# A change to a kernel

A Trainium2 kernel in raw Bass. Each change is traced through the code before it is run; then its result is given, and at the end why.

## The inputs

From the reference program:

~~~python
D_MODEL = 1024
BATCH = 1
SEQ = 256
DEPTH = 2
CHUNK = 64
Q_BLOCK = 128
EPS = 1e-6
NEG_INF = -1e30
GM_WIDTH = 512
GM_GROUPS = 4
GM_CH = GM_WIDTH // GM_GROUPS
GM_SPAN = 128
MLA_HEADS = 4
MLA_Q_RANK = 256
MLA_KV_RANK = 128
MLA_NOPE = 128
MLA_ROPE = 64
MLA_V = 128
ROPE_THETA = 10000.0
DIFF_HEADS = 4
DIFF_HEAD = 64
DIFF_V = 2 * DIFF_HEAD
REL_BUCKETS = 32
REL_MAX_DIST = 128
N_BRANCH = 3
BRANCH_WIDTH = 512
FFN_DENSE = 2816
N_EXPERTS = 8
TOP_K = 2
FFN_EXPERT = 3584
N_DENSE = (DEPTH + 1) // 2
N_MOE = DEPTH // 2
A_COLS = 2 * GM_WIDTH
C_Q_COLS = DIFF_HEADS * 2 * DIFF_HEAD
C_K_COLS = DIFF_HEADS * 2 * DIFF_HEAD
C_V_COLS = DIFF_HEADS * DIFF_V
IN_SIZES = (A_COLS, MLA_Q_RANK, MLA_KV_RANK, MLA_ROPE, C_Q_COLS, C_K_COLS, C_V_COLS)
IN_SPLITS = tuple(int(v) for v in np.cumsum(IN_SIZES)[:-1])
IN_WIDTH = int(sum(IN_SIZES))
kernel_name = 'hybrid_gmlp_mla_diffattn_moe_encoder'
~~~

The reference program's inputs, by name, type and shape:

~~~text
x: float32 [1, 256, 1024]
g_mix: float32 [2, 1024]
w_in: float32 [2, 1024, 3008]
gm_ln_g: float32 [2, 512]
gm_ln_b: float32 [2, 512]
gm_w_s: float32 [2, 4, 128, 128]
gm_b_s: float32 [2, 4, 128]
mla_g_cq: float32 [2, 256]
mla_g_ckv: float32 [2, 128]
mla_w_uq: float32 [2, 256, 768]
mla_w_ukv: float32 [2, 128, 1024]
diff_lq1: float32 [2, 64]
diff_lk1: float32 [2, 64]
diff_lq2: float32 [2, 64]
diff_lk2: float32 [2, 64]
diff_g_sub: float32 [2, 128]
rel_bias: float32 [32, 4]
w_gate: float32 [2, 3, 1024, 1024]
b_gate: float32 [2, 3, 1024]
w_branch: float32 [2, 3, 512, 1024]
w_o: float32 [2, 1024, 1024]
g_ffn: float32 [2, 1024]
ffn_w1: float32 [1, 1024, 2816]
ffn_w3: float32 [1, 1024, 2816]
ffn_w2: float32 [1, 2816, 1024]
moe_router: float32 [1, 1024, 8]
moe_w1: float32 [1, 8, 1024, 3584]
moe_w3: float32 [1, 8, 1024, 3584]
moe_w2: float32 [1, 8, 3584, 1024]
g_final: float32 [1024]
~~~

## The kernel

This version passes the check below. Parts that the changes do not touch are left out, as marked.

~~~python
import math
from contextlib import ExitStack
import concourse.bass as bass
from concourse import mybir
F32 = mybir.dt.float32
F32R = mybir.dt.float32r
I32 = mybir.dt.int32
ALU = mybir.AluOpType
ACT = mybir.ActivationFunctionType
AX = mybir.AxisListType
P = 128
TOKENS, D, DEPTH = 256, 1024, 2
NB = TOKENS // P
KD = D // P
# ... lines 15 to 17 left out
HEADS = 4
GM = 512
QR, KVR, NOPE, ROPE, VD = 256, 128, 128, 64, 128
HD = 64
QC = NOPE + ROPE
CW = QR + KVR + ROPE
FD, FE, NE = 2816, 3584, 8
# ... lines 25 to 28 left out
SLOT = P
EXTRA = 2 * TOKENS // (SLOT + 1)
SLOTS = NE + EXTRA
# ... lines 32 to 37 stand in the diff
    return min(PAIR, FE - PAIR * p)
def pair_units(p):
    return pair_width(p) // 256
ORDER = [(p, m, q) for p, m in ((0, 0), (0, 1), (1, 0), (1, 1), (0, 2), (2, 0), (2, 1), (1, 2), (3, 0), (3, 1), (2, 2), (3, 2))
         for q in range(pair_units(p))]
UNITS = len(ORDER)
assert UNITS == 42 and pair_width(PAIRS - 1) == 512
def unit_end(p, m):
    return max(n for n, (p2, m2, _) in enumerate(ORDER) if (p2, m2) == (p, m))
TURNS = [10, 10, 19, 19, 31, 31, 37]
TAKEN = [14, 14, 23, 23, 35, 35, 40]
GATHERED = 31
HE_TAKEN = [39, 40]
GATES_TURNED = 27
HE = 2 * PAIRS - 1
RING, EHI, EHI_WORK = 14, 4, 3
EARLY = 2
HI_OF = [n % 4 if n < 36 else (n - 36) % 3 for n in range(UNITS)]
# ... lines 56 to 63 left out
R_FFN = R_MIX + DEPTH * KD
# ... lines 65 to 68 left out
ROWS = R_BS + DEPTH * 4
G_ROUTE = R_FFN + KD
T_ID = 0
T_TRI = T_ID + P
T_IOTA = T_TRI + P
T_LOW = T_IOTA + SLOT
T_THR = T_LOW + NE * NE
T_EID = T_THR + NM
# ... lines 77 to 80 left out
T_W = T_SIN + NB * ROPE // 2
MIX_UNITS = 34
G_DQ, G_DK, G_C, G_DV, G_V, G_U = range(6)
G_GATES = [6, 7, 8, 9, 10, 13]
G_BRS = [11, 12, 14, 15, 16, 17]
# ... lines 86 to 88 left out
RAW, HI = 4, 3
# ... lines 90 to 95 left out
    first = sum(1 if i in G_BRS else 2 for i in range(g))
# ... lines 97 to 109 left out
USES = (
# ... lines 111 to 114 left out
    at = [k for k, _ in USES].index(key)
# ... lines 116 to 119 left out
def encoder(nc, ins, out):
    ctx = ExitStack()
    with ctx:
        arena_bytes = 212480
        base = -(-nc.sbuf_base // 512) * 512
        ctx.enter_context(nc.sbuf_tensor("arena", [P, arena_bytes // 4], F32))
        def at(name, offset, shape, dtype=F32):
            size = 4
            for n in shape[1:]:
                size *= n
            assert offset + size <= arena_bytes, name
            return nc.alloc_sbuf_tensor_at(name, shape, dtype, offset=base + offset)
        place = [0]
        def keep(name, shape, dtype=F32):
            size = 4
            for n in shape[1:]:
                size *= n
            t = at(name, place[0], shape, dtype)
            place[0] += -(-size // 32) * 32
            return t
        X = keep("X", [P, NB, D])
        over_xn = place[0]
# ... lines 142 to 146 left out
        over_mask = place[0]
        bmask = keep("bmask", [P, HEADS, SCORE])
        mmask = keep("mmask", [P, SCORE])
        tab = keep("tab", [P, T_W])
        pcol = keep("pcol", [P, ROWS])
# ... lines 152 to 165 left out
        work = place[0]
        def w(name, offset, shape, dtype=F32):
# ... lines 168 to 184 left out
        zeros = w("zeros", o, [P, D])
# ... lines 186 to 234 left out
        E_GATES, E_MERGED = 7, 3
# ... lines 236 to 239 left out
        eraw = [w(f"eraw{i}", a, [P, 2048]) for i, a in enumerate(at_unit)]
# ... lines 241 to 245 left out
        Gg = w("Gg", o + 9216, [P, NB, SLOT])
        GT = w("GT", o + 10240, [SLOT, NB, P])
        o += 11264
        ysb = at("ysb", over_h + 8192, [SLOT, D])
# ... lines 250 to 255 stand in the diff
        lgT = keep("lgT", [NE, TOKENS])
        lg = keep("lg", [P, NB, NE])
        pair = keep("pair", [P, NB, NE * NE])
        pair2 = keep("pair2", [P, NB, NE * NE])
# ... lines 260 to 266 left out
        qS = keep("qS", [P, NB, SLOTS + 1])
        gS = keep("gS", [P, NB, SLOTS + 1])
        need = keep("need", [P, NM])
        idx = keep("idx", [P, NM])
        mm = keep("mm", [P, NM, NM])
        pick = keep("pick", [P, EXTRA, NM])
# ... lines 273 to 280 stand in the diff
        ealo = keep("ealo", [P, 8, SLOT], F32R)
        mark = keep("mark", [P, 1])
        counts = keep("counts", [P, NE])
        shift = keep("shift", [P, NE])
        row0 = keep("row0", [P, NE])
        over = keep("over", [P, NB, NE])
        placed = keep("placed", [P, NB, NE])
        mine_t = keep("mine_t", [P, 4, NB, NE])
        is_last = keep("is_last", [P, SLOTS])
# ... lines 290 to 293 left out
        big = [ctx.enter_context(nc.psum_tensor(f"big{i}", [P, 2, 512], F32)) for i in range(2)]
        small = ctx.enter_context(nc.psum_tensor("small", [P, 4, 512], F32))
        def sem(name):
            return ctx.enter_context(nc.semaphore(name))
# ... lines 298 to 377 left out
        counts_read = sem("counts_read")
# ... lines 379 to 386 left out
        routed = sem("routed")
        eraw_in = [sem(f"eraw_in{i}") for i in range(RING)]
        ehi_ready = sem("ehi_ready")
        elo_ready = sem("elo_ready")
        eunit_done = sem("eunit_done")
        g_ready = sem("g_ready")
        zero_ready = sem("zero_ready")
        zeroed = sem("zeroed")
        rows_ready = sem("rows_ready")
# ... lines 396 to 401 stand in the diff
        early_added = sem("early_added")
        gg_ready = sem("gg_ready")
        gather_done = sem("gather_done")
        he_ready = sem("he_ready")
        sil_done = sem("sil_done")
        act_done = sem("act_done")
        ahi_ready = sem("ahi_ready")
        alo_ready = sem("alo_ready")
        hid_turned = sem("hid_turned")
        hehi_ready = sem("hehi_ready")
        gt_done = sem("gt_done")
        gt_ready = sem("gt_ready")
        y_ready = sem("y_ready")
        y_first = sem("y_first")
# ... lines 416 to 418 left out
        out_done = sem("out_done")
        skew = nc.dram_tensor("skew", [P, HEADS * (2 * TOKENS - 1)], F32, kind="Internal")
# ... lines 421 to 427 stand in the diff
            j = group_units(g).index(u)
            if g < 6:
                c0 = (DQ0, DK0, C0, DV0, V0, U0)[g]
                cols = CW if g == G_C else 512
                src = w_in[l, 512 * j:512 * j + 512, c0:c0 + cols]
            elif g in G_GATES:
                n, half = divmod(G_GATES.index(g), 2)
                src = w_gate[l, n, 512 * j:512 * j + 512, 512 * half:512 * half + 512]
            elif g in G_BRS:
                n, half = divmod(G_BRS.index(g), 2)
                src = w_branch[l, n, :, 512 * half:512 * half + 512]
            else:
                half = g - G_O
                src = w_o[l, 512 * j:512 * j + 512, 512 * half:512 * half + 512]
# ... lines 442 to 444 left out
        def ffn_unit(f, m):
            wd = ffn_width(f)
            if m < 4:
                src = ins["ffn_w1" if m < 2 else "ffn_w3"]
                src = src[0, 512 * (m % 2):512 * (m % 2) + 512, 512 * f:512 * f + wd]
            else:
                src = ins["ffn_w2"][0, 512 * f:512 * f + wd, 512 * (m - 4):512 * (m - 4) + 512]
# ... lines 452 to 461 left out
        def unit_view(t, n):
            p, m, _ = ORDER[n]
            return t[:, :].rearrange("p (k n) -> p k n", n=pair_width(p) if m < 2 else D)
        def hidden_tiles(p):
# ... lines 466 to 471 stand in the diff
            hi, lo = hidden_tiles(p)
            return hi[:, part, :], lo[:, part, :]
        def turn_bank(t):
            return 3 if t % 2 or t == HE - 1 else 2
# ... lines 476 to 479 left out
        def bc(ap, axis, shape):
            return ap.unsqueeze(axis).to_broadcast(shape)
        block = ctx.enter_context(nc.Block())
        @block.sync
        def _(sp):
            for b in range(NB):
                sp.dma_start(X[:, b, :], ins["x"][0, b * P:(b + 1) * P, :]).then_inc(x_in[b], 16)
            for u in range(NU):
                src, kt, cols = units[u]
# ... lines 489 to 497 left out
            def expert_unit(e, n):
                p, m, q = ORDER[n]
                if m < 2:
                    rows = D // pair_units(p)
                    src = ins[("moe_w1", "moe_w3")[m]][0, bass.ds(e, 1), rows * q:rows * q + rows,
                                                       PAIR * p:PAIR * p + pair_width(p)]
                else:
                    r = PAIR * p + 256 * q
                    src = ins["moe_w2"][0, bass.ds(e, 1), r:r + 256, :]
                return src.rearrange("e (k p) n -> p (e k) n", p=P)
            def load_expert(s, e, first=False):
                for n in range(UNITS):
                    if not first or n >= RING:
                        sp.wait_ge(eunit_done, UNITS * s + (n - RING + 1))
                    elif n == 0:
                        sp.wait_ge(merged_ready, 4 * DEPTH)
                    elif n == E_GATES:
                        sp.wait_ge(freed[3], nth_use((DEPTH - 1, "MT3"))[1])
                    elif n == E_GATES + E_MERGED:
# ... lines 517 to 530 stand in the diff
            sp.wait_ge(out_done, 16 * 2 * NB)
        @block.gpsimd
        def _(pool):
# ... lines 534 to 556 left out
            for i, name in enumerate(("diff_lq1", "diff_lk1", "diff_lq2", "diff_lk2")):
                src = ins[name].rearrange("(a l) d -> a (l d)", a=1).to_broadcast([P, DEPTH * HD])
# ... lines 559 to 568 left out
            for b, (c, keys) in enumerate(((0, P), (P, TOKENS))):
                src = bass.AP(skew, TOKENS - 1 - b * P, [[skew_row - 1, P], [width, HEADS], [1, keys]])
                pool.dma_start(bmask[:, :, c:c + keys], src).then_inc(bias_in, 16)
            gate_bias(0)
            pool.wait_ge(x_ready, 4)
            pool.memset(zeros[:, :], 0.0).then_inc(zero_ready, 1)
            pool.wait_ge(zero_ready, 1)
            for s in range(SLOTS + 1):
                pool.wait_ge(unit_done, MIX_UNITS + 6 + 3 * s // 2)
                pool.dma_start(xs_all[SLOT * s:SLOT * s + SLOT, :], zeros[:, :]).then_inc(zeroed, 16)
# ... lines 579 to 585 stand in the diff
            pool.wait_ge(freed[3], nth_use((DEPTH - 1, "MT3"))[1])
            row = ins["g_final"].rearrange("(a d) -> a d", a=1).to_broadcast([P, D])
            pool.dma_start(gfin[:, :], row).then_inc(fin_in, 16)
# ... lines 589 to 591 left out
            for c in range(2):
                for b in range(NB):
                    pool.indirect_dma_start(xs_all[:, :], bass.IndirectOffsetOnAxis(ap=rowi[:, c, b:b + 1], axis=0),
# ... lines 595 to 606 stand in the diff
                slot_in(s + 1)
# ... lines 608 to 614 stand in the diff
            for i in range(2 * NB):
                c, b = divmod(i, NB)
                if i:
                    pool.wait_ge(early_added, i)
                pool.indirect_dma_start(ysb[:, :], None, y_all[:, :],
                                        bass.IndirectOffsetOnAxis(ap=rowi[:, c, b:b + 1], axis=0)).then_inc(early_in, 16)
                pool.wait_ge(early_in, 16 * (i + 1))
                pool.tensor_scalar(ysb[:, :], ysb[:, :], chosen[:, 2 + c, b:b + 1], None, ALU.mult).then_inc(early_scaled, 1)
                pool.wait_ge(early_scaled, i + 1)
                pool.tensor_tensor(X[:, b, :], X[:, b, :], ysb[:, :], ALU.add).then_inc(early_added, 1)
# ... lines 625 to 633 left out
        def first_place(k):
            t = (small[:, 3, :], small[:, 2, :], small[:, 1, :], big[1][:, 0, :])[k // 2]
# ... lines 636 to 641 stand in the diff
        def _(act):
            split = [0]
            def split_to(n):
                while split[0] <= min(n, NU - 1):
                    u = split[0]
                    _, kt, cols = units[u]
                    act.wait_ge(raw_in[u % RAW], 16 * (u // RAW + 1))
                    if u >= HI:
                        act.wait_ge(unit_done, u - HI + 1)
                    act.activation(whi[u % HI][:, 0:kt, 0:cols], raw[u % RAW][:, 0:kt, 0:cols],
                                   ACT.Copy).then_inc(hi_ready, 1)
                    split[0] += 1
            def turned_hi(n, gain, half):
                for k in range(4 * half, 4 * half + 4):
                    act.wait_ge(norm_turned, 4 * n + k // 2 + 1)
                    act.activation(hhi[:, k, :], norm_place(n, k), ACT.Copy,
                                   scale=pcol[:, gain + k:gain + k + 1]).then_inc(norm_hi, 1)
# ... lines 659 to 825 left out
            def unit_hi(s, n):
                act.wait_ge(eraw_in[n % RING], 16 * (UNITS // RING * s + n // RING + 1))
                if not (isinstance(s, int) and s == 0 and n < EHI):
                    act.wait_ge(eunit_done, UNITS * s + hi_before(n))
                act.activation(ehi[HI_OF[n]][:, :], eraw[n % RING][:, :], ACT.Copy).then_inc(ehi_ready, 1)
            def gathered(s, i):
                act.wait_ge(gather_done, 2 * (s - 1) + i + 1)
                for k in range(4):
                    c = G_ROUTE + 4 * i + k
                    a = act.activation(hehi[:, 4 * i + k, :], gather_place(i, k), ACT.Copy, scale=pcol[:, c:c + 1])
                a.then_inc(hehi_ready, 1)
            def outputs(s, last_one=False):
                if last_one:
                    act.wait_ge(y_first, s + 1)
                    act.activation(ysb[:, 0:512], small[0:SLOT, 0, :], ACT.Copy).then_inc(y_half, 1)
                act.wait_ge(eunit_done, UNITS * s + UNITS)
                if last_one:
                    act.activation(ysb[:, 512:1024], small[0:SLOT, 1, :], ACT.Copy).then_inc(y_half, 1)
# ... lines 844 to 850 stand in the diff
                for n in range(UNITS):
                    if first and n == EHI - 1:
                        act.wait_ge(logits_done, 1)
                    if first and n == EARLY:
# ... lines 855 to 863 left out
                    if n == 3 and not first:
                        act.wait_ge(y_out, 16 * s)
                        outputs(s - 1)
                    for p in range(PAIRS):
# ... lines 868 to 874 stand in the diff
                        if n == TAKEN[t]:
                            if first and t == HE - 1:
                                act.wait_ge(scattered, 16 * 2 * NB)
                            turned(s, t)
                    if n == GATES_TURNED + 2 and first:
# ... lines 880 to 886 stand in the diff
            unit_hi(0, 0)
            act.activation(warm[:, 3:4], eps[:, :], ACT.Sqrt)
# ... lines 889 to 894 left out
            def tokens_taken(b):
                act.wait_ge(norm_turned, 12 + 2 * b + 1)
                for k in range(4):
                    act.activation(hT[:, k, P * b:P * b + P], turned_place(b, k), ACT.Copy,
                                   scale=pcol[:, G_ROUTE + k:G_ROUTE + k + 1]).then_inc(xt_act, 1)
# ... lines 900 to 904 left out
            act.activation(nsd[:, 3, :], nvar[:, 3, :], ACT.Sqrt, scale=1.0 / D, bias=eps[:, :]).then_inc(sd_ready, 1)
# ... lines 906 to 908 left out
            for b in range(NB):
                act.activation(xn[:, b, :], X[:, b, :], ACT.Copy, scale=nrs[:, 3, b:b + 1]).then_inc(xn_ready[b], 1)
            for k in range(KD):
                act.wait_ge(first_gather, k // 2 + 1)
                a = act.activation(hehi[:, k, :], first_place(k), ACT.Copy, scale=pcol[:, G_ROUTE + k:G_ROUTE + k + 1])
# ... lines 914 to 922 stand in the diff
            act.activation(warm[:, 4:5], eps[:, :], ACT.Sqrt)
            def last_scale(b):
                act.wait_ge(var_ready, 4 + b + 1)
                act.activation(nsd[:, 4, b:b + 1], nvar[:, 4, b:b + 1], ACT.Sqrt, scale=1.0 / D,
# ... lines 927 to 941 left out
        def _(dve):
            steps = [0]
            def own(ins):
                steps[0] += 1
                ins.then_inc(dve_step, 1)
                dve.wait_ge(dve_step, steps[0])
# ... lines 948 to 1014 left out
            def diff_scores(l, j):
                for i in range(4 * j, 4 * j + 4):
                    bank = wait_filled(l, f"D{i}")
# ... lines 1018 to 1021 left out
                dve.wait_ge(freed[3], nth_use((l, f"D{4 * j + 3}"))[1])
                m = st[:, 10 + j, :].rearrange("p (i b) -> p i b", b=2)
# ... lines 1024 to 1030 stand in the diff
                n, half = divmod(i, 2)
                dve.wait_ge(unit_done, group_end(l, G_GATES[i]))
                dve.wait_ge(gbias_in[i % 3], 16 * (2 * l + i // 3 + 1))
# ... lines 1034 to 1037 left out
            def mixer(l):
                u0 = l * LAYER0_UNITS
                norm(2 * l, R_MIX + KD * l, u0)
                if l == 0:
                    split_to(0)
                    dve.wait_ge(bias_made, 1)
                    dve.tensor_copy(tv[:, :], big[1][0:HEADS, 0, 0:2 * TOKENS - 1]).then_inc(bias_taken, 1)
# ... lines 1045 to 1237 left out
                split_to(u0 + MIX_UNITS)
                if l:
# ... lines 1240 to 1245 stand in the diff
                    else:
                        dve.wait_ge(unit_done, group_end(l, g))
                    part = X[:, b, 512 * (g - G_O):512 * (g - G_O) + 512]
                    dve.tensor_tensor(part, part, big[g % 2][:, b, :], ALU.add).then_inc(x_ready, 1)
# ... lines 1250 to 1324 left out
            dve.tensor_scalar(sel[:, :, :], rank[:, :, :], 2.0, None, ALU.is_lt).then_inc(sel_ready, 1)
# ... lines 1326 to 1329 left out
            places = small[:, 1, 0:NB * NE].rearrange("p (b e) -> p b e", b=NB)
            own(dve.scalar_tensor_tensor(pos[:, :, :], places, 1.0, sel[:, :, :], ALU.add, ALU.mult))
            own(dve.tensor_scalar(qS[:, :, 0:NE], pos[:, :, :], -1.0, None, ALU.add))
            iota = tab[:, T_IOTA:T_IOTA + SLOT]
            def picked():
                for b in range(NB):
# ... lines 1336 to 1342 stand in the diff
                own(dve.tensor_reduce(in_last[:, :, :], of_last[:, :, :, :], AX.X, ALU.add))
                for b in range(NB):
                    i = dve.tensor_scalar(Gg[:, b, :], iota, in_last[:, 0, b:b + 1], in_last[:, 1, b:b + 1],
# ... lines 1346 to 1352 stand in the diff
                                                 hehi[:, 4 * i + k, :].bitcast(F32), ALU.mult, ALU.subtract)
                d.then_inc(he_ready, 1)
            def gate_values():
# ... lines 1356 to 1358 left out
                own(dve.tensor_reduce(lsum[:, :], ex[:, :, :], AX.X, ALU.add))
                own(dve.reciprocal(lrec[:, :], lsum[:, :]))
# ... lines 1361 to 1385 stand in the diff
                        i = dve.tensor_tensor(tmp2[:, j, b, :, :], pick[:, :, :], bc(part[:, b, :], 1, [P, EXTRA, NM]), ALU.mult)
# ... lines 1387 to 1399 stand in the diff
                own(dve.tensor_tensor(over[:, :, :], over[:, :, :], placed[:, :, :], ALU.add))
                for c in range(2):
                    dve.scalar_tensor_tensor(mine_t[:, c, :, :], rank[:, :, :], float(c), over[:, :, :],
# ... lines 1403 to 1410 left out
            dve.tensor_copy(counts[:, :], small[:, 0, 0:NE]).then_inc(counts_read, 1)
            unit_lo(0, 1)
            for k in range(KD):
                dve.wait_ge(first_hehi, k // 2 + 1)
                d = dve.scalar_tensor_tensor(helo[:, k, :], first_place(k), pcol[:, G_ROUTE + k:G_ROUTE + k + 1],
                                             hehi[:, k, :].bitcast(F32), ALU.mult, ALU.subtract)
# ... lines 1417 to 1423 stand in the diff
            def slot(s, first=False):
                for n in range(UNITS):
                    if not first or n >= EARLY:
                        unit_lo(s, n)
# ... lines 1428 to 1433 stand in the diff
                    if n == 21 and first:
                        extra_places()
                    if n == 25 and first:
                        gated()
                    for p in range(PAIRS):
                        if n == unit_end(p, 1) + 3:
                            dve.wait_ge(eunit_done, UNITS * s + unit_end(p, 1) + 1)
                            dve.wait_ge(sil_done, PAIRS * s + p + 1)
                            cols = slice(0, pair_width(p))
                            dve.tensor_tensor(hid[:, cols], hid[:, cols], flat2(big[1][0:SLOT, :, :])[:, cols],
                                              ALU.mult).then_inc(act_done, 1)
                    for t in range(HE):
# ... lines 1446 to 1456 stand in the diff
                dve.wait_ge(ss_ready, 4 + b + 1)
                dve.tensor_tensor(nvar[:, 4, b:b + 1], nss[:, 4, 0, b:b + 1], nss[:, 4, 1, b:b + 1],
                                  ALU.add).then_inc(var_ready, 1)
            for i in range(4):
# ... lines 1461 to 1463 left out
                dve.tensor_tensor(part, part, big[half][:, b, :], ALU.add).then_inc(spread_added, 1)
# ... lines 1465 to 1476 left out
        def _(pe):
# ... lines 1478 to 1563 left out
            def turn(o, src, n=P):
                return pe.transpose(o, src, ident[0:n, 0:n])
# ... lines 1566 to 1836 left out
            def slot(s, first=False):
                for n in range(UNITS):
                    p, m, q = ORDER[n]
                    tiles = unit_view(ehi[HI_OF[n]], n).shape[1]
                    if first and n < 4:
                        pe.wait_ge(first_he, n + 1)
                    elif not first and n in (0, 2):
                        pe.wait_ge(he_ready, 2 * (s - 1) + 1 + n // 2)
# ... lines 1845 to 1856 stand in the diff
                    xhi, xlo = (hehi, helo) if m < 2 else hidden_tiles(p)
                    first_t, last_t = (0, KD - 1) if m < 2 else (0 if p == 0 else -1, tiles * q + tiles - 1 if n == UNITS - 1 else -1)
                    def high(half, k):
                        t = tiles * q + k
                        cols = slice(512 * half, 512 * half + 512)
                        return with_high(out[0:SLOT, half, :], xhi[:, t, :], xlo[:, t, :], hi[:, k, cols], t == first_t)
                    def low(half, k):
                        t = tiles * q + k
                        cols = slice(512 * half, 512 * half + 512)
                        return with_low(out[0:SLOT, half, :], xhi[:, t, :], lo[:, k, cols], t == last_t)
                    if n == UNITS - 1:
# ... lines 1868 to 1874 stand in the diff
                        continue
# ... lines 1876 to 1882 stand in the diff
                    i.then_inc(eunit_done, 1)
                    if n == GATES_TURNED and first:
                        pe.wait_ge(gg_ready, 1)
                        pe.wait_ge(alo_ready, 4)
# ... lines 1887 to 1889 left out
                    for t in range(HE):
                        if n != TURNS[t]:
                            continue
                        pe.wait_ge(act_done, PAIRS * s + t // 2 + 1)
# ... lines 1894 to 1910 stand in the diff
                    i = pe.matmul(first_place(k), X[:, b, k * P:k * P + P], Gm[:, b, :], start=b == 0, stop=b == NB - 1)
# ... lines 1912 to 1920 stand in the diff
                for half in range(2):
                    pe.wait_ge(y_half, half + 1)
                    pe.matmul(big[half][:, b, :], GT[:, b, :], ysb[:, 512 * half:512 * half + 512],
# ... lines 1924 to 1953 left out
COLUMNS = ("g_mix", "g_ffn", "mla_g_cq", "mla_g_ckv", "diff_g_sub", "gm_b_s")
# ... lines 1955 to 1964 left out
    rows = np.concatenate([np.reshape(inputs[name], (-1, P)) for name in COLUMNS])
# ... lines 1966 to 1973 left out
~~~

## The check

Each version is built for the chip and then run in the instruction-level simulator with its race detector on. The run must end, and the outputs must be finite and agree with the reference within bounds. A version can fail by a data race, a semaphore race, a deadlock, NaN or inf, wrong values, a read of memory that it has not written, or a refusal by the build. The simulator fills memory that was never written with NaN and refuses most reads of bytes that still belong to an earlier tile.

## Change 1, to the kernel above

~~~diff
--- before.py
+++ after.py
@@ -32,6 +32,12 @@
 MORE = -(-TOKENS // SLOT) - 1
 NM = NE * MORE
 assert MORE == 1
+LIGHT, CAP = 3, 64
+RANKED = NE - 1
+def slot_row(s):
+    if isinstance(s, int) and s <= LIGHT:
+        return SLOT + CAP * (s - 1) if s else 0
+    return s * SLOT - CAP * LIGHT
 PAIRS = 4
 PAIR = 1024
 def pair_width(p):
@@ -250,6 +256,9 @@
         hid = at("hid", over_h + 12288, [SLOT, PAIR])
         eahi = at("eahi", over_mask, [P, 8, SLOT], F32R)
         xs = xn[:, 0, :]
+        he32 = at("he32", work + 8192 * (RAW + HI + E_GATES + E_MERGED), [P, KD, CAP])
+        ea32 = at("ea32", over_mask, [P, 8, CAP])
+        last32 = at("last32", over_xn + 4096, [P, 4, CAP])
         last_hi = at("last_hi", over_xn + 4096, [P, 4, SLOT], F32R)
         last_lo = at("last_lo", over_xn + 6144, [P, 4, SLOT], F32R)
         place[0] = work + o
@@ -273,8 +282,10 @@
         qm = keep("qm", [P, NB, NE])
         tmp = keep("tmp", [P, EXTRA, NM])
         tmp2 = keep("tmp2", [P, 2, NB, EXTRA, NM])
-        meta = keep("meta", [P, EXTRA + 2])
-        metai = keep("metai", [P, EXTRA + 2], I32)
+        meta = keep("meta", [P, SLOTS + 1])
+        metai = keep("metai", [P, SLOTS + 1], I32)
+        slot_of = keep("slot_of", [P, SLOTS])
+        room = keep("room", [P, NE])
         ones = keep("ones", [P, P])
         gfin = keep("gfin", [P, D])
         place[0] = -(-place[0] // 512) * 512
@@ -396,6 +407,9 @@
         scattered = sem("scattered")
         xs_in = sem("xs_in")
         y_out = sem("y_out")
+        y_left = sem("y_left")
+        light_turned = sem("light_turned")
+        light_taken = sem("light_taken")
         marked = sem("marked")
         early_in = sem("early_in")
         early_scaled = sem("early_scaled")
@@ -421,7 +435,7 @@
         skew_row = HEADS * (2 * TOKENS - 1)
         bias_line = nc.dram_tensor("bias_line", [HEADS, 2 * TOKENS - 1], F32, kind="Internal")
         xs_all = nc.dram_tensor("xs_all", [(SLOTS + 1) * SLOT, D], F32, kind="Internal")
-        y_all = nc.dram_tensor("y_all", [SLOTS * SLOT, D], F32, kind="Internal")
+        y_all = nc.dram_tensor("y_all", [slot_row(SLOTS), D], F32, kind="Internal")
         w_in, w_gate, w_branch, w_o = ins["w_in"], ins["w_gate"], ins["w_branch"], ins["w_o"]
         def mixer_unit(l, u):
             g = next(g for g in range(MIX_GROUPS) if u in group_units(g))
@@ -466,6 +480,10 @@
             if p == PAIRS - 1:
                 return last_hi[:, :, :], last_lo[:, :, :]
             return eahi[:, :, :], ealo[:, :, :]
+        def light_tiles(p):
+            return last32 if p == PAIRS - 1 else ea32
+        def light_width(p):
+            return pair_width(p) // 2
         def turn_tiles(t):
             p, half = divmod(t, 2)
             part = slice(4 * half, 4 * half + 4)
@@ -517,14 +535,11 @@
                         sp.wait_ge(unit_done, NU)
                     sp.dma_start(unit_view(eraw[n % RING], n), expert_unit(e, n)).then_inc(eraw_in[n % RING], 16)
             load_expert(0, 0, first=True)
-            with sp.Fori(1, NE) as s:
-                load_expert(s, s)
             sp.wait_ge(routed, 1)
-            last = sp.value_load(metai[0:1, EXTRA:EXTRA + 1], min_val=NE - 1, max_val=SLOTS - 1)
-            with sp.If(last > NE - 1):
-                with sp.Fori(NE, last + 1) as s:
-                    e = sp.value_load(metai[0:1, bass.ds(s - NE, 1)], min_val=0, max_val=NE - 1)
-                    load_expert(s, e)
+            last = sp.value_load(metai[0:1, SLOTS:SLOTS + 1], min_val=NE - 1, max_val=SLOTS - 1)
+            with sp.Fori(1, last + 1) as s:
+                e = sp.value_load(metai[0:1, bass.ds(s, 1)], min_val=0, max_val=NE - 1)
+                load_expert(s, e)
             for b in range(NB):
                 sp.wait_ge(x_ready, 12 + 2 * b + 2)
                 sp.dma_start(out[0, b * P:(b + 1) * P, 512:1024], xn[:, b, 512:1024]).then_inc(out_done, 16)
@@ -579,7 +594,7 @@
             for s in range(NE - 1, SLOTS):
                 pool.wait_ge(unit_done, MIX_UNITS + 6 + 3 * (s + SLOTS + 2 - NE) // 2)
                 done = y_out if s == NE - 1 else zeroed
-                pool.dma_start(y_all[SLOT * s:SLOT * s + SLOT, :], zeros[:, :]).then_inc(done, 16)
+                pool.dma_start(y_all[slot_row(s):slot_row(s) + SLOT, :], zeros[:, :]).then_inc(done, 16)
             pool.wait_ge(x_ready, 8)
             middle_weights(1)
             gate_bias(1)
@@ -595,12 +610,12 @@
                                             xn[:, b, :], None).then_inc(scattered, 16)
             pool.wait_ge(scattered, 16 * 2 * NB)
             def slot_in(s):
-                pool.dma_start(xs, xs_all[bass.ds(SLOT * s, SLOT), :]).then_inc(xs_in, 16)
+                pool.dma_start(xs, xs_all[bass.ds(slot_row(s), SLOT), :]).then_inc(xs_in, 16)
             slot_in(1)
             pool.tensor_tensor(mark[:, :], eps[:, :], eps[:, :], ALU.add).then_inc(marked, 1)
             pool.wait_ge(routed, 1)
-            last = pool.value_load(metai[0:1, EXTRA:EXTRA + 1], min_val=NE - 1, max_val=SLOTS - 1)
-            with pool.Fori(1, last + 1) as s:
+            last = pool.value_load(metai[0:1, SLOTS:SLOTS + 1], min_val=NE - 1, max_val=SLOTS - 1)
+            def result_waited(s):
                 pool.wait_ge(marked, 2 * s - 1)
                 pool.wait_ge(he_ready, 2 * s)
                 pool.tensor_tensor(mark[:, :], eps[:, :], eps[:, :], ALU.add).then_inc(marked, 1)
@@ -608,7 +623,18 @@
                 pool.wait_ge(marked, 2 * s)
                 pool.wait_ge(y_ready, s)
                 pool.tensor_tensor(mark[:, :], eps[:, :], eps[:, :], ALU.add).then_inc(marked, 1)
-                pool.dma_start(y_all[bass.ds(SLOT * (s - 1), SLOT), :], ysb[:, :]).then_inc(y_out, 16)
+            for s in range(1, LIGHT + 2):
+                result_waited(s)
+                if s == 1:
+                    pool.dma_start(y_all[0:SLOT, :], ysb[:, :]).then_inc(y_out, 16)
+                    continue
+                rows = slice(slot_row(s - 1), slot_row(s - 1) + CAP)
+                pool.dma_start(y_all[rows, 0:512], ysb[0:CAP, 0:512]).then_inc(y_left, 16)
+                pool.wait_ge(y_left, 16 * (s - 1))
+                pool.dma_start(y_all[rows, 512:1024], ysb[CAP:P, 0:512]).then_inc(y_out, 16)
+            with pool.Fori(LIGHT + 2, last + 1) as s:
+                result_waited(s)
+                pool.dma_start(y_all[bass.ds(slot_row(s - 1), SLOT), :], ysb[:, :]).then_inc(y_out, 16)
             pool.wait_ge(marked, 2 * last + 1)
             pool.wait_ge(y_out, 16 * (last + 1))
             pool.tensor_tensor(mark[:, :], eps[:, :], eps[:, :], ALU.add).then_inc(marked, 1)
@@ -636,6 +662,8 @@
             return t[:, SLOT * (k % 2):SLOT * (k % 2) + SLOT]
         def gather_place(i, k):
             return big[i][:, 1, SLOT * k:SLOT * k + SLOT]
+        def wide(s):
+            return 0 if isinstance(s, int) and s == 0 else s - LIGHT
         def flat2(ap):
             return ap.rearrange("p a n -> p (a n)")
         @block.scalar
@@ -844,7 +872,7 @@
                     return
                 act.activation(ysb[:, :], flat2(small[0:SLOT, 0:2, :]), ACT.Copy).then_inc(y_ready, 1)
             def turned(s, t):
-                act.wait_ge(hid_turned, HE * s + t + 1)
+                act.wait_ge(hid_turned, HE * wide(s) + t + 1)
                 hi, _ = turn_tiles(t)
                 act.activation(hi.rearrange("p a n -> p (a n)"), small[:, turn_bank(t), :], ACT.Copy).then_inc(ahi_ready, 1)
             def slot(s, first=False):
@@ -868,7 +896,7 @@
                         if n == unit_end(p, 0) + 4:
                             act.wait_ge(eunit_done, UNITS * s + unit_end(p, 0) + 1)
                             if p:
-                                act.wait_ge(hid_turned, HE * s + 2 * p)
+                                act.wait_ge(hid_turned, HE * wide(s) + 2 * p)
                             act.activation(hid[:, 0:pair_width(p)], flat2(big[0][0:SLOT, :, :])[:, 0:pair_width(p)],
                                            ACT.Silu).then_inc(sil_done, 1)
                     for t in range(HE):
@@ -880,7 +908,32 @@
                         act.wait_ge(gt_done, 1)
                         act.activation(GT[:, :, :].rearrange("j b t -> j (b t)"), small[0:SLOT, 2, 0:NB * P],
                                        ACT.Copy).then_inc(gt_ready, 1)
-                    if n in HE_TAKEN:
+                    if n in HE_TAKEN and not first:
+                        act.wait_ge(eunit_done, UNITS * s + unit_end(PAIRS - 1, 1) + 1)
+                        gathered(s + 1, HE_TAKEN.index(n))
+            def light_slot(s):
+                for n in range(UNITS):
+                    if n == 3:
+                        act.wait_ge(y_out, 16 * s)
+                        if s == 1:
+                            outputs(0)
+                        else:
+                            act.wait_ge(eunit_done, UNITS * s)
+                            act.activation(ysb[:, 0:512], small[:, 0, :], ACT.Copy).then_inc(y_ready, 1)
+                    for p in range(PAIRS):
+                        if n == unit_end(p, 0):
+                            act.wait_ge(eunit_done, UNITS * s + n + 1)
+                            if p:
+                                act.wait_ge(light_turned, PAIRS * (s - 1) + p)
+                            act.activation(hid[:, 0:light_width(p)], big[0][:, 0, 0:light_width(p)],
+                                           ACT.Silu).then_inc(sil_done, 1)
+                        if n == TURNS[2 * p]:
+                            act.wait_ge(light_turned, PAIRS * (s - 1) + p + 1)
+                            tiles = light_width(p) // P
+                            src = small[:, turn_bank(2 * p), 0:2 * tiles * CAP].rearrange("p (j h t) -> p j h t", j=tiles, h=2)
+                            dst = light_tiles(p)[:, 0:2 * tiles, :].rearrange("p (h j) t -> p j h t", h=2)
+                            act.activation(dst, src, ACT.Copy).then_inc(light_taken, 1)
+                    if n in HE_TAKEN and s == LIGHT:
                         act.wait_ge(eunit_done, UNITS * s + unit_end(PAIRS - 1, 1) + 1)
                         gathered(s + 1, HE_TAKEN.index(n))
             act.wait_ge(unit_done, NU - 3)
@@ -914,9 +967,11 @@
                 if k % 2:
                     a.then_inc(first_hehi, 1)
             slot(0, first=True)
+            for s in range(1, LIGHT + 1):
+                light_slot(s)
             act.wait_ge(routed, 1)
-            last = act.value_load(metai[0:1, EXTRA:EXTRA + 1], min_val=NE - 1, max_val=SLOTS - 1)
-            with act.Fori(1, last + 1) as s:
+            last = act.value_load(metai[0:1, SLOTS:SLOTS + 1], min_val=NE - 1, max_val=SLOTS - 1)
+            with act.Fori(LIGHT + 1, last + 1) as s:
                 slot(s)
             act.wait_ge(early_added, 2 * NB)
             outputs(last, last_one=True)
@@ -1024,7 +1079,7 @@
                 negated_max(sd[:, 4 * j:4 * j + 4, :], m[:, :, 0], 0, P)
                 negated_max(sd[:, 4 * j:4 * j + 4, :], m[:, :, 1], P, TOKENS).then_inc(dmax_ready, 1)
             def unit_lo(s, n):
-                dve.wait_ge(ehi_ready, UNITS * s + n + 1)
+                dve.wait_ge(ehi_ready, UNITS * wide(s) + n + 1)
                 dve.tensor_tensor(elo[n % RING][:, :], eraw[n % RING][:, :],
                                   ehi[HI_OF[n]][:, :].bitcast(F32), ALU.subtract).then_inc(elo_ready, 1)
             def gate(l, i):
@@ -1240,6 +1295,10 @@
                     dve.memset(ones[:, :], 1.0)
                     dve.memset(qS[:, :, :], -1.0)
                     dve.memset(gS[:, :, :], 0.0)
+                    dve.memset(meta[:, 0:1], 0.0)
+                    dve.memset(slot_of[:, 0:1], 0.0)
+                    dve.memset(room[:, 0:1], float(SLOT))
+                    dve.tensor_copy(slot_of[:, NE:SLOTS], tab[:, T_IOTA + NE:T_IOTA + SLOTS])
                 def add(b, g):
                     if b == 0:
                         dve.wait_ge(first_block, 4 * l + g - G_O + 1)
@@ -1336,7 +1395,7 @@
                     i = dve.tensor_scalar(Gm[:, b, :], iota, qS[:, b, 0:1], nrs[:, 3, b:b + 1], ALU.is_equal, ALU.mult)
                 i.then_inc(g_ready, 1)
             def gated():
-                own(dve.tensor_scalar(is_last[:, :], iota[:, 0:SLOTS], meta[:, EXTRA:EXTRA + 1], None, ALU.is_equal))
+                own(dve.tensor_scalar(is_last[:, :], slot_of[:, :], meta[:, SLOTS:SLOTS + 1], None, ALU.is_equal))
                 for j, part in enumerate((qS, gS)):
                     i = dve.tensor_tensor(of_last[:, j, :, :], part[:, :, 0:SLOTS], bc(is_last[:, :], 1, [P, NB, SLOTS]), ALU.mult)
                 own(i)
@@ -1346,7 +1405,7 @@
                                           ALU.is_equal, ALU.mult)
                 i.then_inc(gg_ready, 1)
             def gathered(s, i):
-                dve.wait_ge(hehi_ready, 2 * (s - 1) + i + 1)
+                dve.wait_ge(hehi_ready, 2 * (s - 1 - LIGHT) + i + 1)
                 for k in range(4):
                     c = G_ROUTE + 4 * i + k
                     d = dve.scalar_tensor_tensor(helo[:, 4 * i + k, :], gather_place(i, k), pcol[:, c:c + 1],
@@ -1361,25 +1420,39 @@
                 for b in range(NB):
                     i = dve.tensor_scalar(gS[:, b, 0:NE], ex[:, b, :], lrec[:, b:b + 1], None, ALU.mult)
                 own(i)
-            thr = tab[:, T_THR:T_THR + NM].rearrange("p (e r) -> p e r", r=MORE)
-            thr1 = tab[:, T_THR:T_THR + NM]
+            def ranked():
+                dve.wait_ge(counts_read, 1)
+                others = counts[:, 1:NE]
+                shape = [P, RANKED, RANKED]
+                less, even = (t[:, 0, 0:RANKED * RANKED].rearrange("p (e f) -> p e f", e=RANKED) for t in (pair, pair2))
+                before = tab[:, T_LOW:T_LOW + NE * NE].rearrange("p (e f) -> p e f", e=NE)[:, 1:NE, 1:NE]
+                dve.tensor_tensor(less, bc(others, 1, shape), bc(others, 2, shape), ALU.is_lt)
+                own(dve.tensor_tensor(even, bc(others, 1, shape), bc(others, 2, shape), ALU.is_equal))
+                own(dve.tensor_tensor(even, even, before, ALU.mult))
+                own(dve.tensor_tensor(less, less, even, ALU.add))
+                own(dve.tensor_reduce(slot_of[:, 1:NE], less, AX.X, ALU.add))
+                own(dve.tensor_scalar(slot_of[:, 1:NE], slot_of[:, 1:NE], 1.0, None, ALU.add))
+                dve.tensor_scalar(room[:, 1:NE], slot_of[:, 1:NE], float(LIGHT), float(CAP - SLOT), ALU.is_le, ALU.mult)
+                own(dve.tensor_tensor(even, bc(slot_of[:, 1:NE], 1, shape), bc(tab[:, T_IOTA + 1:T_IOTA + NE], 2, shape),
+                                      ALU.is_equal))
+                dve.tensor_scalar(room[:, 1:NE], room[:, 1:NE], float(SLOT), None, ALU.add)
+                own(dve.tensor_tensor(even, even, bc(tab[:, T_EID + 1:T_EID + NE], 1, shape), ALU.mult))
+                own(dve.tensor_reduce(meta[:, 1:NE], even, AX.X, ALU.add))
             def extra_slots():
-                dve.wait_ge(counts_read, 1)
-                own(dve.tensor_tensor(need[:, :].rearrange("p (e r) -> p e r", r=MORE), bc(counts[:, :], 2, [P, NE, MORE]),
-                                      thr, ALU.is_gt))
-                dve.tensor_reduce(meta[:, EXTRA:EXTRA + 1], need[:, :], AX.X, ALU.add)
+                own(dve.tensor_tensor(need[:, :], counts[:, :], room[:, :], ALU.is_gt))
+                dve.tensor_reduce(meta[:, SLOTS:SLOTS + 1], need[:, :], AX.X, ALU.add)
                 own(dve.tensor_tensor(mm[:, :, :], tab[:, T_TRIM:T_TRIM + NM * NM].rearrange("p (m n) -> p m n", n=NM),
                                       bc(need[:, :], 1, [P, NM, NM]), ALU.mult))
-                dve.tensor_scalar(meta[:, EXTRA:EXTRA + 1], meta[:, EXTRA:EXTRA + 1], float(NE - 1), None, ALU.add)
+                dve.tensor_scalar(meta[:, SLOTS:SLOTS + 1], meta[:, SLOTS:SLOTS + 1], float(NE - 1), None, ALU.add)
                 own(dve.tensor_reduce(idx[:, :], mm[:, :, :], AX.X, ALU.add))
                 for i in range(EXTRA):
                     d = dve.scalar_tensor_tensor(pick[:, i, :], idx[:, :], float(i), need[:, :], ALU.is_equal, ALU.mult)
                 own(d)
                 own(dve.tensor_tensor(tmp[:, :, :], pick[:, :, :], bc(tab[:, T_EID:T_EID + NM], 1, [P, EXTRA, NM]), ALU.mult))
-                dve.tensor_reduce(meta[:, 0:EXTRA], tmp[:, :, :], AX.X, ALU.add)
+                dve.tensor_reduce(meta[:, NE:SLOTS], tmp[:, :, :], AX.X, ALU.add)
             def extra_places():
                 for b in range(NB):
-                    i = dve.tensor_tensor(qm[:, b, :], qS[:, b, 0:NE], thr1, ALU.subtract)
+                    i = dve.tensor_tensor(qm[:, b, :], qS[:, b, 0:NE], room[:, :], ALU.subtract)
                 own(i)
                 for j, part in enumerate((qm[:, :, :], gS[:, :, 0:NE])):
                     for b in range(NB):
@@ -1387,13 +1460,15 @@
                 own(i)
                 dve.tensor_reduce(qS[:, :, NE:SLOTS], tmp2[:, 0, :, :, :], AX.X, ALU.add)
                 own(dve.tensor_reduce(gS[:, :, NE:SLOTS], tmp2[:, 1, :, :, :], AX.X, ALU.add))
-                dve.tensor_copy(metai[:, 0:EXTRA + 1], meta[:, 0:EXTRA + 1]).then_inc(routed, 1)
+                dve.tensor_copy(metai[:, :], meta[:, :]).then_inc(routed, 1)
             def destinations():
                 places = qS[:, :, 0:NE]
-                eid = tab[:, T_EID:T_EID + NE]
-                dve.tensor_scalar(row0[:, :], eid, float(SLOT), None, ALU.mult)
-                dve.tensor_scalar(shift[:, :], idx[:, :], float(SLOT), float(SLOT * (NE - 1)), ALU.mult, ALU.add)
-                own(dve.tensor_scalar(over[:, :, :], places, float(SLOT), None, ALU.is_ge))
+                own(dve.tensor_scalar(row0[:, :], slot_of[:, 0:NE], -1.0, float(LIGHT), ALU.add, ALU.min))
+                own(dve.tensor_scalar(row0[:, :], row0[:, :], 0.0, -float(CAP), ALU.max, ALU.mult))
+                own(dve.scalar_tensor_tensor(row0[:, :], slot_of[:, 0:NE], float(SLOT), row0[:, :], ALU.mult, ALU.add))
+                dve.tensor_scalar(shift[:, :], idx[:, :], float(SLOT), float(slot_row(NE)), ALU.mult, ALU.add)
+                own(dve.tensor_tensor(over[:, :, :], places, bc(room[:, :], 1, [P, NB, NE]), ALU.is_ge))
+                own(dve.tensor_tensor(shift[:, :], shift[:, :], room[:, :], ALU.subtract))
                 dve.tensor_tensor(placed[:, :, :], places, bc(row0[:, :], 1, [P, NB, NE]), ALU.add)
                 own(dve.tensor_tensor(shift[:, :], shift[:, :], row0[:, :], ALU.subtract))
                 own(dve.tensor_tensor(over[:, :, :], over[:, :, :], bc(shift[:, :], 1, [P, NB, NE]), ALU.mult))
@@ -1417,7 +1492,7 @@
                 if k % 2:
                     d.then_inc(first_he, 1)
             def turned(s, t):
-                dve.wait_ge(ahi_ready, HE * s + t + 1)
+                dve.wait_ge(ahi_ready, HE * wide(s) + t + 1)
                 hi, lo = turn_tiles(t)
                 dve.tensor_tensor(lo.rearrange("p a n -> p (a n)"), small[:, turn_bank(t), :],
                                   hi.rearrange("p a n -> p (a n)").bitcast(F32), ALU.subtract).then_inc(alo_ready, 1)
@@ -1428,6 +1503,7 @@
                     if n == 7 and first:
                         gate_values()
                     if n == 12 and first:
+                        ranked()
                         extra_slots()
                     if n == 16 and first:
                         destinations()
@@ -1446,11 +1522,32 @@
                         if n == TAKEN[t]:
                             turned(s, t)
                     if n in HE_TAKEN:
-                        gathered(s + 1, HE_TAKEN.index(n))
+                        if first:
+                            light_gathered(s + 1, HE_TAKEN.index(n))
+                        else:
+                            gathered(s + 1, HE_TAKEN.index(n))
+            def light_gathered(s, i):
+                dve.wait_ge(gather_done, 2 * (s - 1) + i + 1)
+                dve.wait_ge(eunit_done, UNITS * (s - 1) + unit_end(PAIRS - 1, 1) + 1)
+                src = big[i][:, 1, 0:4 * CAP].rearrange("p (k t) -> p k t", k=4)
+                gain = pcol[:, G_ROUTE + 4 * i:G_ROUTE + 4 * i + 4]
+                dve.tensor_tensor(he32[:, 4 * i:4 * i + 4, :], src, bc(gain, 2, [P, 4, CAP]), ALU.mult).then_inc(he_ready, 1)
+            def light_slot(s):
+                for n in range(UNITS):
+                    for p in range(PAIRS):
+                        if n == unit_end(p, 1):
+                            dve.wait_ge(eunit_done, UNITS * s + n + 1)
+                            dve.wait_ge(sil_done, PAIRS * s + p + 1)
+                            cols = slice(0, light_width(p))
+                            dve.tensor_tensor(hid[:, cols], hid[:, cols], big[1][:, 0, cols], ALU.mult).then_inc(act_done, 1)
+                    if n in HE_TAKEN:
+                        (gathered if s == LIGHT else light_gathered)(s + 1, HE_TAKEN.index(n))
             slot(0, first=True)
+            for s in range(1, LIGHT + 1):
+                light_slot(s)
             dve.wait_ge(routed, 1)
-            last = dve.value_load(metai[0:1, EXTRA:EXTRA + 1], min_val=NE - 1, max_val=SLOTS - 1)
-            with dve.Fori(1, last + 1) as s:
+            last = dve.value_load(metai[0:1, SLOTS:SLOTS + 1], min_val=NE - 1, max_val=SLOTS - 1)
+            with dve.Fori(LIGHT + 1, last + 1) as s:
                 slot(s)
             dve.wait_ge(early_added, 2 * NB)
             def last_sum(b):
@@ -1845,12 +1942,12 @@
                     if m < 2 and q == 0 and p:
                         pe.wait_ge((sil_done, act_done)[m], PAIRS * s + p)
                     if m == 2:
-                        pe.wait_ge(alo_ready, HE * s + (HE if p == PAIRS - 1 else 2 * p + 1 + q // 2))
+                        pe.wait_ge(alo_ready, HE * wide(s) + (HE if p == PAIRS - 1 else 2 * p + 1 + q // 2))
                         if n == unit_end(0, 2) - 3 and not first:
                             pe.wait_ge(y_ready, s)
                         elif n == unit_end(0, 2) - 3:
                             pe.wait_ge(counts_read, 1)
-                    pe.wait_ge(ehi_ready, UNITS * s + n + 1)
+                    pe.wait_ge(ehi_ready, UNITS * wide(s) + n + 1)
                     hi, lo = unit_view(ehi[HI_OF[n]], n), unit_view(elo[n % RING], n)
                     halves = range(pair_width(p) // 512 if m < 2 else 2)
                     out = big[m] if m < 2 else small
@@ -1868,7 +1965,7 @@
                         for half in halves:
                             for k in range(tiles):
                                 high(half, k)
-                            pe.wait_ge(elo_ready, UNITS * s + n + 1)
+                            pe.wait_ge(elo_ready, UNITS * wide(s) + n + 1)
                             for k in range(tiles):
                                 i = low(half, k)
                             i.then_inc((y_first, eunit_done)[half], 1)
@@ -1876,7 +1973,7 @@
                     for k in range(tiles):
                         for half in halves:
                             high(half, k)
-                    pe.wait_ge(elo_ready, UNITS * s + n + 1)
+                    pe.wait_ge(elo_ready, UNITS * wide(s) + n + 1)
                     for k in range(tiles):
                         for half in halves:
                             i = low(half, k)
@@ -1894,17 +1991,51 @@
                         if t == 4 and first:
                             pe.wait_ge(gt_ready, 1)
                         if t == HE - 1:
-                            pe.wait_ge(alo_ready, HE * s + HE - 1)
+                            pe.wait_ge(alo_ready, HE * wide(s) + HE - 1)
                         for k in range(4):
                             c = 512 * (t % 2) + k * P
                             i = turn(small[:, turn_bank(t), SLOT * k:SLOT * k + SLOT], hid[:, c:c + P], SLOT)
                         i.then_inc(hid_turned, 1)
                     if n == GATHERED:
-                        pe.wait_ge(xs_in, 16 * (s + 1))
-                        for j in range(2):
-                            for k in range(4):
-                                i = turn(gather_place(j, k), xs[:, (4 * j + k) * P:(4 * j + k + 1) * P])
-                            i.then_inc(gather_done, 1)
+                        gather(s + 1, CAP if first else SLOT)
+            def gather(s, rows):
+                pe.wait_ge(xs_in, 16 * s)
+                for j in range(2):
+                    for k in range(4):
+                        i = turn(big[j][:, 1, rows * k:rows * k + rows], xs[0:rows, (4 * j + k) * P:(4 * j + k + 1) * P], rows)
+                    i.then_inc(gather_done, 1)
+            def light_slot(s):
+                for n in range(UNITS):
+                    p, m, q = ORDER[n]
+                    if n == 0:
+                        pe.wait_ge(he_ready, 2 * s)
+                    if m < 2 and q == 0 and p:
+                        pe.wait_ge((sil_done, act_done)[m], PAIRS * s + p)
+                    if m == 2:
+                        pe.wait_ge(light_taken, PAIRS * (s - 1) + p + 1)
+                        if p == 0 and q == 0:
+                            pe.wait_ge(y_ready, s)
+                    pe.wait_ge(eraw_in[n % RING], 16 * (UNITS // RING * s + n // RING + 1))
+                    raw32 = unit_view(eraw[n % RING], n)
+                    tiles = raw32.shape[1]
+                    cols = light_width(p) if m < 2 else 512
+                    out, x32 = (big[m][:, 0, :], he32) if m < 2 else (small[:, 0, :], light_tiles(p))
+                    for k in range(tiles):
+                        t = tiles * q + k
+                        start = t == 0 and (m < 2 or p == 0)
+                        stop = t == KD - 1 if m < 2 else n == UNITS - 1 and k == tiles - 1
+                        for side in range(2):
+                            i = pe.matmul(out[CAP * side:CAP * side + CAP, 0:cols], x32[:, t, :],
+                                          raw32[:, k, cols * side:cols * side + cols], start=start, stop=stop)
+                    i.then_inc(eunit_done, 1)
+                    for p in range(PAIRS):
+                        if n == TURNS[2 * p]:
+                            pe.wait_ge(act_done, PAIRS * s + p + 1)
+                            for j in range(light_width(p) // P):
+                                i = turn(small[:, turn_bank(2 * p), P * j:P * j + P], hid[:, P * j:P * j + P])
+                            i.then_inc(light_turned, 1)
+                    if n == GATHERED:
+                        gather(s + 1, CAP if s < LIGHT else SLOT)
             pe.wait_ge(g_ready, 1)
             for k in range(KD):
                 for b in range(NB):
@@ -1912,9 +2043,11 @@
                 if k % 2:
                     i.then_inc(first_gather, 1)
             slot(0, first=True)
+            for s in range(1, LIGHT + 1):
+                light_slot(s)
             pe.wait_ge(routed, 1)
-            last = pe.value_load(metai[0:1, EXTRA:EXTRA + 1], min_val=NE - 1, max_val=SLOTS - 1)
-            with pe.Fori(1, last + 1) as s:
+            last = pe.value_load(metai[0:1, SLOTS:SLOTS + 1], min_val=NE - 1, max_val=SLOTS - 1)
+            with pe.Fori(LIGHT + 1, last + 1) as s:
                 slot(s)
             pe.wait_ge(he_ready, 2 * last + 2)
             for b in range(NB):
~~~

### Trace

1. Hunks in order.
- Constants: `LIGHT, CAP = 3, 64`, `RANKED = 7`, `slot_row`.
- `he32`, `ea32`, `last32` are placed over older bytes. `meta`/`metai` grow to 12 columns; `slot_of` and `room` are new.
- Semaphores `y_left`, `light_turned`, `light_taken`; `y_all` shrinks; `light_tiles`, `light_width`.
- sync: one loop over slots with the expert read from `metai`.
- gpsimd: rows by `slot_row`; slots 0 to 3 stored by unrolled code.
- `wide(s)`; scalar: `light_slot`, loop from slot 4.
- vector: memsets, `ranked`, changed `extra_slots`, `extra_places`, `destinations`, `light_gathered`, `light_slot`.
- tensor: `gather`, `light_slot`, waits by `wide(s)`.

2. Rows. EXTRA = 512 // 129 = 3, SLOTS = 11. `slot_row` gives 0, 128, 192, 256, then 320, 448, up to 1088 for slot 10, and 1216 for 11. `y_all` has 1216 rows; the last zero write covers 1088 to 1215. The largest possible xs read ends at 1216 + 128 = 1344, below 12 * 128 = 1536. In bounds.

3. Do device-side destinations agree? `row0`: slot 0 gives min(-1, 3), max 0, so 0; slot 1 gives 128; slot 2 gives 256 - 64 = 192; slot 3 gives 384 - 128 = 256; slot 4 gives 512 - 192 = 320. An overflow token gets `places + row0 + shift - room - row0`, with `shift = idx * 128 + 832`; `slot_row(8)` is 832. They agree.

4. `ranked`. `less[e,f]` is counts_f < counts_e; ties are broken by the triangular table, so the ranks are 0 to 6, plus 1 gives slots 1 to 7. `meta[:, 1:NE]` sums expert ids where `slot_of[f] == i + 1`: the inverse map. `pair` and `pair2` hold 64 columns and 49 are used. Each dependent read sits behind an `own`; the un-owned `room` op is followed by an owned op before `room` is read again. The skill's warning on stale same-engine reads in its VectorE page is thereby met.

5. Is every new byte written? `meta` column 0 by memset, 1 to 7 by `ranked`, 8 to 10 and 11 by `extra_slots`; `room` column 0 and `slot_of` columns 0 and 8 to 10 in the `if l:` block. The copy to `metai` of all 12 columns is covered. Growth is 160 bytes per partition; the total cannot be formed from printed lines.

6. Can more than 3 overflows occur? Three experts above 128 take at least 387, leaving 125; a fourth, even a light one above 64, needs another heavy at least as large, 130 more. All three lights above 64 force seven counts of 65 or more, 455, and raising one to 129 gives 519. For these cases three suffices. A light count is at most 512 / 5 = 102, inside 64 + 128.

7. ORDER by hand: (0,0) 0-3, (0,1) 4-7, (1,0) 8-11, (1,1) 12-15, (0,2) 16-19, (2,0) 20-23, (2,1) 24-27, (1,2) 28-31, (3,0) 32-33, (3,1) 34-35, (2,2) 36-39, (3,2) 40-41.

8. Light matmul. `x32[:, t, :]` is [128, 64], moving operand up to 512 fp32 columns, output partitions 0-63 or 64-127 of one bank. Does the second side's `start` clear the first side's bits? The PSUM page bounds a clear to the bank and the quadrants written, so quadrants 0-1 and 2-3 are separate. For m = 2, `start` holds only at p 0, q 0, k 0. A start at partition 64 is a legal column tile.

9. Layout. Feature = half * (w/2) + 128 j + partition. The turn leaves column 128 j + 64 h + t; the copy sends (j, h, t) to tile h * tiles + j. w2 rows use t = 2q + k, the same tile number. For p = 3, w/2 = 256, tiles 2, four of `last32`. Correct.

10. Light slot 1 for deadlock. PE units 0-3; act at 3 waits `y_out` 16 (the zero write), runs `outputs(0)`, then Silu. DVE at 7 multiplies; PE unit 8 waits `sil_done` 5; PE turns at 10 after `act_done` 5; act at 10 takes it; Silu p 1 at 11 waits `light_turned` 1. PE 16 waits `light_taken` 1 and `y_ready` 1, both earlier. Unit 28 needs the take at 19, 36 the take at 31, 40 the take at 37. No cycle appears.

11. Reuse of `ea32`: the p 1 take follows the turn after unit 19, the last reader of p 0; the p 2 take follows unit 31. Bank 2 is turned into again only after PE waited the previous `light_taken` at 16, 28 or 36; p 3 uses bank 3. `hid` for the next p waits `light_turned`; p 0 of the next slot follows act's own wait at 37.

12. `he32` starts at unit 17 of the work area. Its former owner's lines are left out; RING 14 plus `EHI_WORK` 3 make 17 units, which suggests `hehi`, placed after them. If so, its last slot 0 reader is unit 35, and `light_gathered` waits `eunit_done` 36. For slot 4, act's `gathered(4)` waits `eunit_done` 126 + 36 = 162, unit 35 of slot 3, also the last reader of `he32`.

13. Gathers. PE writes `big[j][:, 1]` at 31 with `rows` 64; slot 0's p 2 product was waited through `act_done` at the turns just before. Light matmuls use only bank 0 of each `big`, so DVE's read of bank 1 collides with nothing. After slot 3's gather the next writer is slot 4: it waits `he_ready` 7 at unit 0 and 8 at unit 2; light gathers supply 6 and `gathered(4)` two more.

14. Counters by `wide`. Slot 4 has wide 1: `ehi_ready` 42 + n + 1, `hid_turned`/`alo_ready` 7 + ..., all produced by slot 0 and slot 4 only. `hehi_ready` for s = 4 waits i + 1; act skips `gathered` in slot 0 and runs it at LIGHT, so these are the first increments.

15. Stores. At s = 2, `y_left` 16 is waited before the second half, so `y_out` means both halves landed. act in slot s waits 16 s, so slot s-2 is stored before `ysb` is rewritten. Slot 4's `outputs(3)` copies banks 0 and 1; bank 1 is stale but written in slot 0, and only columns 0:512 are stored for slot 3. Final `16 * (last + 1)` counts one zero write plus slots 0 to last-1.

16. Waits of removed lines: sync's former static loop for experts 1-7 now waits `routed`, raised at DVE unit 21 of slot 0, which needs only slot 0's loads. PE light waits `eraw_in` at 16(3s + n//14 + 1), matching three loads per ring place per slot. Reloading still waits `eunit_done`.

17. Last slot: `last` is at least 7, never light; `slot_of == last` selects that expert's or extra's column. `light` and `wide` forms do not mix there.

18. Weighing: no failure was followed through. The riskiest access is `he32` over hidden bytes, closed on printed lines by `dve.wait_ge(eunit_done, UNITS * (s - 1) + unit_end(PAIRS - 1, 1) + 1)`. Remaining doubt is the unseen placement and the space total. The forecast is a pass.

Verdict before the run: it passes the check (chance of passing: 82 in 100).

### Result

The version deadlocked.

~~~text
DeadlockException: Deadlock detected!
simulate(): machine quiescent with 27 timeline(s) still parked — deadlock:
  core 0 I-10158: parked on SemWait { wait: SyncWait { sync_type: semaphore, id: 251, ant_name: Some("y_half"), wait_mode: sem_ge_imm, wait_value: Some(1), wait_reg: None }, receive_overhead_ns: 29 }
  core 0 I-10179: parked on SemWait { wait: SyncWait { sync_type: semaphore, id: 96, ant_name: Some("barrier_Pool_Activation_PE_DVE_SP_gather"), wait_mode: sem_ge_imm, wait_value: Some(4), wait_reg: None }, receive_overhead_ns: 8 }
  core 0 I-2307: parked on SemWait { wait: SyncWait { sync_type: semaphore, id: 250, ant_name: Some("y_first"), wait_mode: sem_ge_reg, wait_value: None, wait_reg: Some("Activation_tmp_2304") }, receive_overhead_ns: 8 }
  core 0 I-3766: parked on SemWait { wait: SyncWait { sync_type: semaphore, id: 252, ant_name: Some("spread_done"), wait_mode: sem_ge_imm, wait_value: Some(1), wait_reg: None }, receive_overhead_ns: 7 }
[cut]
~~~

## Trying a fix

I-2307 waits on `y_first` with a count in an Activation register: `act.wait_ge(y_first, s + 1)` in `outputs(last, last_one=True)`, so it asks for last + 1. I-10158 waits for `y_half` 1, which only that call raises; `spread_done` likely waits behind it, and the list is cut. The tensor engine raises `y_first` only in `slot`, at unit 41, half 0. The change sends slots 1 to 3 through `light_slot`, which raises only `eunit_done` there. Slot 0 and slots 4 to last give 1 + (last - 3) = last - 2, three short. The wait must count wide slots only: `wide(last) + 1` = last - 2. Raising `y_first` in `light_slot` would add signals nobody needs. The other printed per-slot counters either rise in light slots or already use `wide` or an offset of `LIGHT`.

~~~diff
--- before.py
+++ after.py
@@ -865,5 +865,5 @@
             def outputs(s, last_one=False):
                 if last_one:
-                    act.wait_ge(y_first, s + 1)
+                    act.wait_ge(y_first, wide(s) + 1)
                     act.activation(ysb[:, 0:512], small[0:SLOT, 0, :], ACT.Copy).then_inc(y_half, 1)
                 act.wait_ge(eunit_done, UNITS * s + UNITS)
~~~

The wait becomes last - 2, which is reached exactly when the final wide slot finishes its first half, so `ysb` is filled, `y_half` rises and the tail can proceed. It still cannot pass early, because the last increment is needed. No memory is added, and `wide` already serves register counts. The run had reached this tail, so earlier waits held; wrong values or a race among the final accesses could still show. A pass is likely. Chance of passing: 88 in 100.

The patched version ran through, but was refused by a rule of the check.

~~~text
negative_wait: it waits on a semaphore against a negative constant, or a register that may be negative, for which a chip waits for ever: leave such a wait out: ['Activation_tmp_2304']
~~~

### A second try, on top of the first

The first try's cause held, since the run went through, but its patch fell short. The rule names one register, `Activation_tmp_2304`, the one in which I-2307 waited on `y_first`; with the patch it likely holds the count `wide(s) + 1`, that is last - 3 + 1. With `last` at least NE - 1 = 7 the count is at least 5, yet the subtraction on the loaded value is likely what the check cannot bound below by zero. The loop waits through `wide` are not named. So the wait must go back to `s + 1`, and the three missing counts must come from `light_slot`: its last unit raises `y_first` on the last side 0 matmul, just before the side 1 matmul raises `eunit_done`. Then 1 + 3 + (last - 3) = last + 1.

~~~diff
--- before.py
+++ after.py
@@ -865,5 +865,5 @@
             def outputs(s, last_one=False):
                 if last_one:
-                    act.wait_ge(y_first, wide(s) + 1)
+                    act.wait_ge(y_first, s + 1)
                     act.activation(ysb[:, 0:512], small[0:SLOT, 0, :], ACT.Copy).then_inc(y_half, 1)
                 act.wait_ge(eunit_done, UNITS * s + UNITS)
@@ -2028,4 +2028,6 @@
                             i = pe.matmul(out[CAP * side:CAP * side + CAP, 0:cols], x32[:, t, :],
                                           raw32[:, k, cols * side:cols * side + cols], start=start, stop=stop)
+                            if n == UNITS - 1 and k == tiles - 1 and side == 0:
+                                i.then_inc(y_first, 1)
                     i.then_inc(eunit_done, 1)
                     for p in range(PAIRS):
~~~

Every slot from 0 to last now raises `y_first` once, so last + 1 is reached by the final slot's first half and no earlier. The register holds a sum with no subtraction, as before the change. The side 0 matmul carries only this signal, and the side 1 matmul keeps `eunit_done`, so no instruction gets two. The first try ran through, which leaves little room for a hidden fault. A pass is expected. Chance of passing: 93 in 100.

The patched version passed the check.

The pass bears out that `light_slot` owed the three counts. The patched version was not run on a chip. The patch cures the fault and gives up no overlap and no part of the change. The first try's "would add signals nobody needs" is false: the wait for `s + 1` needs them. Mending the wait with `wide(s) + 1` ended the deadlock too, but the check refused that form. With `min_val=NE - 1` on `last`, that count is at least 5, so the printed lines show no negative wait there: against the first try, the second patch only meets the check. Why the check took that register as possibly negative, and not the loop's waits through `wide`, is not printed. The second try's "must" is too strong: a wait for the full `eunit_done` count ahead of both copies would also do without the `y_first` wait, though it would hold the first copy until the second half is done.

## Why change 1 failed

A wait for at least a count ends only if that many increments come. Before the change `slot` ran for every slot, so the absolute slot number was also the count. A chip would hang too: the Trainium skill's page on debugging hangs lists unsatisfiable semaphore waits as a cause (not run). The refusal adds a rule of the check: it takes no wait against a register that may be negative.

The trace in hindsight. Step 14 is where the fault was missed. It went through "Counters by `wide`" and checked `ehi_ready`, `hid_turned`, `alo_ready` and `hehi_ready`, but left out `y_first`, another counter raised inside the full `slot`, whose wait the diff does not convert.

Step 17 repeated the gap. It settled that the last slot is "never light" and which column it selects, without counting what the final `outputs` call waits for. Its "`light` and `wide` forms do not mix there" is false: the wait there counts every slot, while only the full slots raised `y_first`. Step 10 traced light slot 1 and found "No cycle appears". That is true of that slot, but the deadlock is a shortfall met after the loop.

Printed lines were enough: the call `outputs(last, last_one=True)`, its `act.wait_ge(y_first, s + 1)` in the unchanged scalar code, the increment `i.then_inc((y_first, eunit_done)[half], 1)` in the tensor `slot`, and the failing version's tensor `light_slot`, whose only increments are `eunit_done`, `light_turned` and, through `gather`, `gather_done`. Step 18 is false in leaving only the unseen placement and the space total in doubt: the chance of 82 rested on a semaphore list that was not complete.

To carry over. When some trips of a loop move to a new body, list every semaphore the old body increments. For each, recount the total against every wait on it, including waits after the loop that use an absolute trip number.
